# A change to a kernel

A Trainium2 kernel in raw Bass. Each change is traced through the code before it is run; then its result is given, and at the end why.

## The inputs

From the reference program:

~~~python
D_MODEL = 1024
BATCH = 1
SEQ = 512
DEPTH = 1
N_META = 16
EPS = 1e-6
ATT_HEADS = 8
ATT_HEAD_DIM = 64
ATT_WIDTH = ATT_HEADS * ATT_HEAD_DIM
Q_BLOCK = 128
HGRN_HEADS = 8
HGRN_K = 128
HGRN_V = 128
HGRN_KEY_WIDTH = HGRN_HEADS * HGRN_K
HGRN_WIDTH = HGRN_HEADS * HGRN_V
HGRN_CHUNK = 64
N_GROUPS = 4
EXPERTS_PER_GROUP = 8
N_EXPERTS = N_GROUPS * EXPERTS_PER_GROUP
TOP_K = 2
EXPERT_FF = 512
MOE_BLOCK = 128
IN_SIZES = (ATT_WIDTH, ATT_WIDTH, ATT_WIDTH, ATT_HEADS, HGRN_KEY_WIDTH, HGRN_KEY_WIDTH, HGRN_WIDTH, HGRN_WIDTH, D_MODEL, D_MODEL)
IN_WIDTH = sum(IN_SIZES)
D_FF = 2816
FOURIER_GROUPS = 8
FOURIER_GROUP_DIM = 64
D_FOURIER = FOURIER_GROUPS * FOURIER_GROUP_DIM
D_SCONV = 512
SCONV_WIDTH = 3
DN_HEADS = 4
DN_HEAD_DIM = 128
D_DN = DN_HEADS * DN_HEAD_DIM
DN_CONV_WIDTH = 3
CHUNK = 64
N_BRANCH = 3
PROJ_SIZES = (D_FOURIER, 3 * D_SCONV, 3 * D_DN, D_DN, 2 * DN_HEADS, 2 * DN_HEADS, N_BRANCH * D_MODEL)
_drawn_inputs = setup_inputs
def setup_inputs(seed=0):
    out = dict(first_inputs(seed))
    for name, value in second_inputs(seed + 1).items():
        if name != "x":
            out[name + "_2"] = value
    return out
def setup_inputs(seed=0):
    import zlib
    import numpy as np
    out = dict(_drawn_inputs(seed))
    spreads = {}
    factors = {'hgrn_norm_w': 3.416, 'b_router_group': 6.093, 'b_router_expert': 4.662, 'dn_norm_2': 3.91}
    for name, (base, spread) in spreads.items():
        noise = np.random.default_rng([zlib.crc32(name.encode()), seed]).standard_normal(out[name].shape)
        drawn = base * np.exp(spread * noise) if base else spread * noise
        out[name] = jnp.asarray(drawn.astype(out[name].dtype))
    for name, factor in factors.items():
        out[name] = (out[name] * factor).astype(out[name].dtype)
    return out
~~~

## The kernel

This version passes the check below. Parts that the changes do not touch are left out, as marked.

~~~python
from contextlib import ExitStack
import numpy as np
import concourse.bass as bass
from concourse import mybir
F32 = mybir.dt.float32
F32R = mybir.dt.float32r
I32 = mybir.dt.int32
U32 = mybir.dt.uint32
ALU = mybir.AluOpType
ACT = mybir.ActivationFunctionType
AX = mybir.AxisListType.X
MUL, ADD, SUB, MAX = ALU.mult, ALU.add, ALU.subtract, ALU.max
D, NM, S, L = 1024, 16, 512, 528
# ... lines 14 to 33 left out
    at, n = {}, 0
    for name, w in widths.items():
        at[name] = n
# ... lines 37 to 74 left out
    for n, (r0, r1) in enumerate(FOLD):
# ... lines 76 to 85 left out
    def next(self):
        self.n += 1
        return self.sem
# ... lines 89 to 91 left out
    def at(self, n):
        return self.sem, self.base + n
    def last(self):
        return self.sem, self.base + self.n
class Signals:
    def __init__(self, nc):
        self.nc, self.idle, self.open, self.count = nc, {}, [], 0
    def take(self, engine, name):
        idle = self.idle.setdefault(engine, [])
        if idle:
            sem, base = idle.pop(0)
        else:
            self.count += 1
            sem, base = self.nc.alloc_semaphore(f"{engine}_{name}{self.count}"), 0
        s = Sig(sem, base, engine)
        self.open.append(s)
        return s
    def pe(self, name):
        return self.take("pe", name)
    def dve(self, name):
        return self.take("dve", name)
    def act(self, name):
        return self.take("act", name)
# ... lines 115 to 125 left out
class K:
    def __init__(self, nc, a, out):
        self.nc, self.a, self.out = nc, a, out
        self.P, self.V, self.A, self.G, self.SP = nc.tensor, nc.vector, nc.scalar, nc.gpsimd, nc.sync
        self.sig = Signals(nc)
        self.ps = nc.alloc_psum_tensor("ps", [128, 8, 512], F32).ap()
# ... lines 132 to 142 left out
        self.ident = self.con["id"]
        self.wf, self.wr = sb("wf", [128, 8, 8]), sb("wr", [128, 8, 36])
        self.hT = sb("hT", [128, 8, L])
        self.uT, self.ul = self.both("uT", [128, 8, L])
# ... lines 147 to 153 left out
        at = -(-self.nc.sbuf_base // 32) * 32
        x = st.enter_context(self.nc.sbuf_tensor(name, shape, F32)).ap() if st else self.sb(name, shape)
        return x, self.nc.alloc_sbuf_tensor_at(name + "r", shape, F32R, offset=at).ap()
    def at(self, name, shape, offset, dt=F32):
        return self.nc.alloc_sbuf_tensor_at(name, shape, dt, offset=offset).ap()
    def high(self, st, name):
        self.uh = st.enter_context(self.nc.sbuf_tensor(name, [128, 8, L], F32R)).ap()
    def mm(self, out, lhsT, rhs, start, stop):
        return self.P.matmul(out, lhsT, rhs, start=start, stop=stop, skip_group_check=True)
# ... lines 163 to 171 left out
    def take(self, *banks):
        for value in dict.fromkeys(v for b in banks for v in self.until[b]):
            self.P.wait_ge(*value)
        for b in banks:
            self.until[b] = ()
# ... lines 177 to 193 left out
    def take_back(self, n):
        first = len(self.slots) - n
# ... lines 196 to 213 left out
    def join(self, *sigs):
        for eng in (self.P, self.V, self.A, self.G):
            for s in sigs:
                eng.wait_ge(*s.last())
# ... lines 218 to 226 left out
def linear(k, b, w, x, r0, r1, first=None):
# ... lines 228 to 233 left out
def linear3(k, b, w, xh, xl, r0, r1, first=None, at=0):
    wh, wl = w
    n = len(wh)
    for t in range(n):
        if first:
            k.P.wait_ge(*first.at(at + t + 1))
        for p, (w, x) in enumerate(((wh, xh), (wh, xl), (wl, xh))):
            for j, (c0, c1) in enumerate(split(r0, r1)):
                ins = k.mm(k.ps[:, b + j, 0:c1 - c0], w[t], x[t][:, c0:c1],
                           t == 0 and p == 0, t == n - 1 and p == 2)
    return ins
def beside3(k, parts, banks, ws, xh, xl, r0, r1, t):
    ins = []
    k.P.wait_ge(*parts.high.at(t + 1))
    for b, (wh, wl) in zip(banks, ws):
# ... lines 249 to 252 left out
    for b, (wh, wl) in zip(banks, ws):
# ... lines 254 to 259 left out
class Norm:
    def __init__(self, k, r0, gathered=False):
        self.k, self.r0, self.n = k, r0, L - r0
        self.gathered = k.sig.dve("gathered") if gathered else None
        sig = k.sig
        self.square, self.sumsq, self.log, self.root = sig.act("square"), sig.pe("sumsq"), sig.act("log"), sig.act("root")
        self.scaled = sig.dve("scaled")
# ... lines 267 to 277 left out
    def sum_pe(self, m):
        k = self.k
        if m == 0:
            k.take(6, 7)
        k.P.wait_ge(*self.square.at(m + 1))
        for j, (c0, c1) in enumerate(split(self.r0, L)):
            ins = k.mm(k.ps[:, 6 + j, 0:c1 - c0], k.ones, k.sq[:, m % 2, c0:c1], m == 0, m == 7)
        ins.then_inc(self.sumsq.next(), 1)
        if m == 7:
            k.give((6, 7), self.log.at(1))
# ... lines 288 to 294 left out
    def gathered_pe(self):
        k = self.k
        k.take(6, 7)
        k.P.wait_ge(*self.gathered.at(7))
        for j, (c0, c1) in enumerate(split(0, self.n)):
            ins = k.mm(k.ps[:, 6 + j, 0:c1 - c0], k.ones, k.rb[:, c0:c1], True, True)
        ins.then_inc(self.sumsq.next(), 1)
        k.give((6, 7), self.log.at(1))
# ... lines 303 to 312 left out
        k.A.activation(rb, rb, ACT.Exp, scale=-0.5).then_inc(self.root.next(), 1)
    def scale_dve(self, x, w, out, m, *values):
        k = self.k
        after(k.V, *values)
        if m == 0:
            k.V.wait_ge(*self.root.at(1))
        k.V.scalar_tensor_tensor(out=out[:, m, self.r0:L], in0=x[:, m, self.r0:L], scalar=w[m],
                                 in1=k.rb[:, 0:self.n], op0=MUL, op1=MUL).then_inc(self.scaled.next(), 1)
    def high_act(self, parts, m):
        k, r0 = self.k, self.r0
        parts.high_act(k.uT[:, m, r0:L], k.uh[:, m, r0:L], self.scaled.at(m + 1))
    def low_dve(self, parts, m, *values):
        k, r0 = self.k, self.r0
        parts.low_dve(k.uT[:, m, r0:L], k.uh[:, m, r0:L], k.ul[:, m, r0:L], m, *values)
class Entry:
    def __init__(self, k, r0, gains, y, hi, lo, ahead):
        self.k, self.r0, self.n, self.gains, self.W = k, r0, L - r0, gains, ahead
        self.y, self.hi, self.lo = y, hi, lo
        sig = k.sig
# ... lines 332 to 342 left out
        k.V.scalar_tensor_tensor(out=self.lo[:, m, c], in0=k.hT[:, m, c], scalar=self.gains[m],
                                 in1=self.hi[:, m, c].bitcast(F32), op0=MUL, op1=SUB).then_inc(self.parts.low.next(), 1)
# ... lines 345 to 355 left out
    def sum_pe(self):
        k, b = self.k, 6 if self.r0 == 0 else 7
        banks = tuple(range(b, 8))
        k.take(*banks)
        k.P.wait_ge(*self.gathered.at(7))
        for j, (c0, c1) in enumerate(split(self.r0, L)):
            ins = k.mm(k.ps[:, b + j, 0:c1 - c0], k.ones, self.y[:, 0, c0:c1], True, True)
        ins.then_inc(self.sumsq.next(), 1)
        k.give(banks, self.log.at(1))
# ... lines 365 to 372 left out
        k.A.activation(rb, rb, ACT.Exp, scale=-0.5).then_inc(self.root.next(), 1)
class Split:
    def __init__(self, k, name):
        self.k, self.place, self.size, self.before = k, [], [], {}
        self.cast, self.rest, self.used = k.sig.act("cast" + name), k.sig.dve("rest" + name), k.sig.pe("used" + name)
# ... lines 378 to 393 left out
    def rest_dve(self, i):
        if i < len(self.place):
            self.k.V.wait_ge(*self.cast.at(i + 1))
            high, low = self.halves(i)
            self.k.V.tensor_tensor(low, self.part(i), high.bitcast(F32), SUB).then_inc(self.rest.next(), 1)
# ... lines 399 to 403 left out
        self.before[i] = j
# ... lines 405 to 407 left out
    def halves_pe(self, i):
        self.k.P.wait_ge(*self.rest.at(i + 1))
        n = self.size[i] // 128
        return [[h[:, 128 * t:128 * t + 128] for t in range(n)] for h in self.halves(i)]
class Parts:
    def __init__(self, k, name):
        self.k, self.high, self.low = k, k.sig.act("high" + name), k.sig.dve("low" + name)
# ... lines 415 to 418 left out
        V, h = self.k.V, h.bitcast(F32)
# ... lines 420 to 442 left out
    def act(self, W):
        k = self.k
        for m in range(8):
            self.n.square_act(k.hT, m, k.ld_h[m // 2].last())
        W.cast_act(0)
        W.cast_act(1)
        self.n.root_act()
        for m in range(8):
            self.n.high_act(self.parts, m)
    def pe(self):
        for m in range(8):
            self.n.sum_pe(m)
    def dve(self, read, W):
        k = self.k
        W.rest_dve(0)
        W.rest_dve(1)
        for m in range(10):
            if m < 8:
                self.n.scale_dve(k.hT, [k.vec["mix"][:, i:i + 1] for i in range(8)], k.uT, m, k.ld_h[m // 2].last())
            if m >= 2:
                self.n.low_dve(self.parts, m - 2, read.at(m - 1))
class Attention:
# ... lines 465 to 467 left out
        self.k, self.norm, self.parts, self.oaT = k, norm, parts, oaT
# ... lines 469 to 472 left out
        self.prob, self.probT = sb("P", [128, 3, L]), sb("PT", [128, 3, 5, 128])
        self.sm = sb("sm", [128, 3, 4])
        sig = k.sig
# ... lines 476 to 484 left out
        self.W = Split(k, "a")
        k.lend(*k.both("amore", [128, 3, SLOT], st))
        self.bank = {}
# ... lines 488 to 493 left out
    def pe(self):
        k, P = self.k, self.k.P
        P.wait_ge(*k.ld_wf.last())
        self.bank["forget"] = b = k.pair()
        for t in range(8):
            P.wait_ge(*self.norm.scaled.at(t + 1))
            for j, (c0, c1) in enumerate(split(0, L)):
                ins = k.mm(k.ps[0:8, b + j, 0:HF], k.wf[:, t, :], k.uT[:, t, c0:c1], t == 0, t == 7)
            ins.then_inc(self.forget.next(), 1)
        k.give((b, b + 1), self.gate_dve.at(1))
        self.project_pe(0)
        for n in range(len(self.TODO) + 2):
            if n < len(self.TODO):
                if n % 8 == 3 and n < 24:
                    self.project_pe(n // 8 + 1)
                self.score_pe(n)
            if 1 <= n <= len(self.TODO):
                self.turn_pe(n - 1)
            if n >= 2:
                self.value_pe(n - 2)
    def project_pe(self, p):
        k, W = self.k, self.W
        uh, ul = tiles(k.uh, 8), tiles(k.ul, 8)
        w = W.halves_pe(3 * p)
        self.bank["q", p] = b = k.pair()
        linear3(k, b, w, uh, ul, NM, L, None if p else self.parts.low).then_inc(W.used.next(), 1)
# ... lines 520 to 522 left out
        linear3(k, b, w, uh, ul, 0, L).then_inc(W.used.next(), 1)
# ... lines 524 to 526 left out
        linear3(k, b, w, uh, ul, 0, L).then_inc(W.used.next(), 1)
        k.give((b, b + 1), self.vd_out.at(p + 1))
        self.bank["vturn", p] = b = k.pair()
        P = k.P
# ... lines 531 to 537 left out
    def score_pe(self, n):
        k, P = self.k, self.k.P
# ... lines 540 to 550 left out
        k.mm(k.ps[:, b + 1, 0:128], k.ident, k.con["tri"], False, True).then_inc(self.score.next(), 1)
        k.give((b, b + 1), self.exp.at(n + 1))
    def turn_pe(self, n):
        k, P = self.k, self.k.P
# ... lines 555 to 562 left out
        k, P = self.k, self.k.P
# ... lines 564 to 576 left out
    def act(self):
        k, A = self.k, self.k.A
# ... lines 579 to 584 left out
        A.activation(f1, f1, ACT.Exp, scale=-1.0).then_inc(g.next(), 1)
        A.wait_ge(*g.last())
        A.activation(f1, f1, ACT.Ln, bias=1.0).then_inc(g.next(), 1)
        self.project_act(0)
        for n in range(len(self.TODO) + 2):
# ... lines 590 to 599 left out
            if 1 <= n <= len(self.TODO):
                m = n - 1
                A.wait_ge(*self.turned.at(m + 1))
                A.copy(self.probT[0:NM, m % 3, 0, :], k.ps[0:NM, self.bank["turn", m] + 1, 0:128]).then_inc(
                    self.turn_act.next(), 1)
            if n >= 2 and (n - 2) % 8 == 7:
                p = (n - 2) // 8
                A.wait_ge(*self.value.at(n - 1))
                A.copy(self.oaT[:, p, :], k.ps[:, 6, :]).then_inc(self.o_out.next(), 1)
    def score_view(self, b, q):
        return self.k.ps[:, b:b + 2, :].rearrange("p a c -> p (a c)")[:, 512 - NM - 128 * q:640]
    def project_act(self, p):
        k, A, i = self.k, self.k.A, p % 2
        W = self.W
# ... lines 614 to 622 left out
        A.copy(two(self.vd), k.wide(self.bank["v", p])).then_inc(self.vd_out.next(), 1)
# ... lines 624 to 626 left out
        A.copy(self.va[0:NM, i, 0, :], k.ps[0:NM, b + 1, 0:128]).then_inc(self.v_out.next(), 1)
    def dve(self):
        k, V = self.k, self.k.V
# ... lines 630 to 669 left out
        k, V, i = self.k, self.k.V, p % 2
# ... lines 671 to 683 left out
class Branch:
# ... lines 685 to 687 left out
        sig = k.sig
        self.prod = sig.pe("bprod")
        self.sigm, self.mixed = sig.act("bsigm"), sig.dve("bmixed")
        self.part, self.chunk, self.bank = {}, {}, {}
    def load(self, W, m):
        k = self.k
        self.W = W
# ... lines 695 to 697 left out
    def pe(self, m, pair):
        k, P = self.k, self.k.P
        wh, wl = self.W.halves_pe(self.part[m])
# ... lines 701 to 718 left out
    def act(self, m):
        k, A, i = self.k, self.k.A, self.part[m]
        self.W.ahead_act(i)
        for _ in range(7):
            yield 1
        k.table(ACT.Tanh)
        A.wait_ge(*self.W.used.at(i + 1))
        A.activation(self.gt[:, m % 2, :], k.ps[:, self.bank["gate", m], :], ACT.Tanh,
                     scale=0.5).then_inc(self.sigm.next(), 1)
        for _ in range(4):
            yield 1
    def dve(self, m):
        k, V = self.k, self.k.V
        self.W.ahead_dve(self.part[m])
        for _ in range(11):
            yield 1
        V.wait_ge(*self.sigm.at(m + 1))
        V.wait_ge(*self.prod.at(m + 1))
        if m == 0:
            V.wait_ge(*k.spilled.last())
        V.scalar_tensor_tensor(out=k.hT[:, m, NM:L], in0=self.gt[:, m % 2, :], scalar=1.0,
                               in1=k.ps[:, self.bank["prod", m], :], op0=ADD, op1=MUL).then_inc(self.mixed.next(), 1)
# ... lines 741 to 752 left out
class Hgrn:
# ... lines 754 to 764 left out
        sig = k.sig
        self.vd, self.vd_out, self.vturn = k.sq[:, 1, :], sig.act("hvd"), sig.pe("hvturn")
        self.lvl, self.diag = sig.pe("hlevel"), sig.pe("hdiag")
        self.kturn, self.kv, self.o_pe, self.sum = sig.pe("hkturn"), sig.pe("hkv"), sig.pe("ho"), sig.pe("hsum")
# ... lines 769 to 778 left out
        self.W, self.part = W, part
        self.bank = {}
# ... lines 781 to 802 left out
    def pe(self):
        fill = Fill()
        for h in range(10):
            fill.rest += ([self.project_pe(h)] if h < 8 else []) + [self.branch.pe(m, self.pair) for m in BESIDE[h]]
            for n in range(8 if h else 0):
                if h < 9:
                    self.level_pe(h - 1, n)
                fill(STEPS[h][0])
                if h >= 2:
                    self.output_pe(h - 2, n)
                fill(STEPS[h][1])
            fill(1000)
    def product_pe(self, n, h, r0, free):
        k, W = self.k, self.W
        wh, wl = W.halves_pe(self.part[n, h])
        self.bank[n, h] = b = self.pair()
# ... lines 819 to 828 left out
        k, P = self.k, self.k.P
# ... lines 830 to 841 left out
        k, P, i = self.k, self.k.P, h % 2
# ... lines 843 to 866 left out
    def output_pe(self, h, beat):
        k, P, i, i3 = self.k, self.k.P, h % 2, h % 3
# ... lines 869 to 887 left out
        if beat == 6:
            self.bank["sum", h] = b = self.row()
            P.wait_ge(*self.o_sq.at(h + 1))
            k.mm(k.ps[:, b, :], k.ones, k.sq[:, 0, 0:S], True, True).then_inc(self.sum.next(), 1)
            k.give((b,), self.o_log.at(h + 1))
    def act(self):
        A, lbv = self.k.A, self.lbv
# ... lines 895 to 921 left out
    def project_act(self, h):
        k, A, i, i3 = self.k, self.k.A, h % 2, h % 3
# ... lines 924 to 938 left out
        A.copy(two(self.vd), k.wide(self.bank["v", h])).then_inc(self.vd_out.next(), 1)
# ... lines 940 to 946 left out
        A.copy(self.vv[0:NM, i3, 0, :], k.ps[0:NM, b + 1, 0:128]).then_inc(self.v_out.next(), 1)
        yield 1
    def level_act(self, h, n):
        A, i = self.k.A, h % 2
# ... lines 951 to 962 left out
    def turn_act(self, h):
        k, A, i = self.k, self.k.A, h % 2
        A.wait_ge(*self.kturn.at(h + 1))
        A.copy(self.kdt[:, i, 1:5, :].rearrange("p a c -> p (a c)"), k.ps[:, 4, :])
        A.copy(self.kdt[0:NM, i, 0, :], k.ps[0:NM, 5, 0:128]).then_inc(self.kdt_out.next(), 1)
    def output_act(self, h, n):
        k, A, i = self.k, self.k.A, h % 2
# ... lines 970 to 972 left out
        if n == 7:
            k.table(ACT.Ln)
            A.wait_ge(*self.sum.at(h + 1))
# ... lines 976 to 978 left out
            A.activation(rb, k.ps[:, self.bank["sum", h], :], ACT.Ln, bias=k.eps[:, 0:1], scale=1.0 / 128).then_inc(
# ... lines 980 to 983 left out
        k, V = self.k, self.k.V
# ... lines 985 to 1014 left out
        k, V, W, i = self.k, self.k.V, self.W, h % 2
# ... lines 1016 to 1041 left out
        k, V, i = self.k, self.k.V, h % 2
# ... lines 1043 to 1093 left out
        k, V, i, i3 = self.k, self.k.V, h % 2, h % 3
# ... lines 1095 to 1114 left out
class MixOut:
    def __init__(self, k, st, oh, oh_at, gt, nrm, W):
        self.k, self.oh, self.oh_at, self.gt, self.nrm, self.W = k, oh, oh_at, gt, nrm, W
# ... lines 1118 to 1120 left out
        sig = k.sig
# ... lines 1122 to 1125 left out
        self.bank = {}
    def product_pe(self, i, xh, xl, r0, first, free):
        k = self.k
        w = self.W.halves_pe(i)
        self.bank[i] = b = k.pair()
        linear3(k, b, w, tiles(xh, 8), tiles(xl, 8), r0, r0 + S, first).then_inc(self.W.used.next(), 1)
        k.give((b, b + 1), free)
    def pe(self):
        k = self.k
        for m in range(8):
            self.product_pe(2 * m, k.uh, k.ul, NM, None, self.sigm.at(m + 1))
            self.product_pe(2 * m + 1, self.oH, self.oL, 0, None if m else self.po.low, self.gated.at(m + 1))
        for m in range(8):
            self.product_pe(16 + m, k.uh, k.ul, NM, None if m else self.pm.low, self.h_out.at(m + 1))
        k.P.wait_ge(*k.ld_wr.last())
        self.lg_bank = b = k.pair()
        for m in range(0, 4, 2):
            self.logits_pe(m)
        self.nrm.gathered_pe()
        for m in range(4, 8, 2):
            self.logits_pe(m)
        k.give((b, b + 1), self.lg_out.at(2))
# ... lines 1148 to 1159 left out
        k, A, W = self.k, self.k.A, self.W
# ... lines 1161 to 1182 left out
        k, V, W = self.k, self.k.V, self.W
# ... lines 1184 to 1215 left out
def block1(k):
    loads = [k.ld_vec, k.ld_con, k.ld_wf, k.ld_wr]
    with ExitStack() as st:
        k.high(st, "buh")
        oaT = st.enter_context(k.nc.sbuf_tensor("oaT", [128, 4, S], F32)).ap()
        with ExitStack() as st2:
            first = FirstNorm(k)
# ... lines 1223 to 1256 left out
        norm = Norm(k, NM, True)
# ... lines 1258 to 1265 left out
class Route:
    def __init__(self, k, st, mix, nxt):
        self.k, self.mix, self.norm, self.nxt = k, mix, mix.nrm, nxt
# ... lines 1269 to 1282 left out
        self.xT, self.hT = sb("exT", [128, 2, 8, 64]), sb("ehT", [128, 2, 4, 64])
# ... lines 1284 to 1286 left out
        sig = k.sig
# ... lines 1288 to 1292 left out
        self.summed = sig.dve("rsummed")
# ... lines 1294 to 1297 left out
        self.bank = {}
    def pe(self):
        k, P = self.k, self.k.P
# ... lines 1301 to 1318 left out
        P.wait_ge(*self.summed.at(4))
        k.mm(k.ps[:, b, 32:128], k.ones, flat(self.pre[:, 0:3, :]), False, True)
        ins = k.mm(k.ps[:, b + 1, 0:32], k.ones, self.pre[:, 3, :], True, True)
# ... lines 1322 to 1346 left out
        A, ps, b = self.k.A, self.k.ps, self.bank["row", i]
# ... lines 1348 to 1351 left out
    def act(self):
        k, A = self.k, self.k.A
        self.norm.root_act()
        A.wait_ge(*self.tturn.at(1))
        A.copy(self.rt, k.ps[:, self.bank["lturn"] + 1, 0:4]).then_inc(self.rooted.next(), 1)
        A.wait_ge(*self.rooted.at(1))
        self.row_act(0)
        gd = self.g4[:, 2, :]
        k.table(ACT.Exp)
        A.wait_ge(*self.gdiff.at(1))
        A.activation(gd, gd, ACT.Exp).then_inc(self.gexp.next(), 1)
        self.row_act(1)
        self.row_act(2)
        v2 = self.s[:, 5, 0:4]
        A.wait_ge(*self.vdiff.at(1))
        A.activation(v2, v2, ACT.Exp).then_inc(self.vexp.next(), 1)
        self.row_act(3)
# ... lines 1369 to 1375 left out
        V, s, m = self.k.V, self.step, self.s[:, 3, 0:4]
# ... lines 1377 to 1382 left out
    def dve(self):
        k, V, mix, iota = self.k, self.k.V, self.mix, self.k.con["io"]
        for j in range(8):
            V.tensor_scalar(self.row[:, 64 * j:64 * j + 64], iota, 64.0 * j, None, ADD)
        V.tensor_scalar(self.io, iota, -1.0, 64.0, MUL, ADD).then_inc(self.step.next(), 1)
        V.wait_ge(*self.norm.root.at(1))
        for h, lgT in enumerate((self.lgT, self.lgT2)):
            V.wait_ge(*mix.logits.at(7 + h))
            p = slice(64 * h, 64 * h + 36)
            V.tensor_tensor(lgT, k.ps[p, mix.lg_bank, :], k.rb[p, 0:S], MUL).then_inc(self.lg_out.next(), 1)
        self.choose_dve()
        self.place_dve()
    def choose_dve(self):
        k, V, s = self.k, self.k.V, self.step
# ... lines 1397 to 1428 left out
        V.scalar_tensor_tensor(out=ee, in0=oh[:, 0], scalar=-BIG, in1=ee, op0=MUL, op1=ADD).then_inc(s.next(), 1)
# ... lines 1430 to 1446 left out
        V.tensor_copy(self.pre[:, 0, :], e2[:, 0, :]).then_inc(self.summed.next(), 1)
        for i in range(1, 4):
            V.wait_ge(*self.summed.last())
            V.tensor_tensor(self.pre[:, i, :], self.pre[:, i - 1, :], e2[:, i, :], ADD).then_inc(self.summed.next(), 1)
        self.expert_dve()
    def expert_dve(self):
        k, V, s = self.k, self.k.V, self.step
# ... lines 1454 to 1458 left out
    def place_dve(self):
        k, V, s = self.k, self.k.V, self.step
        oh, iota, b = self.oh, k.con["io"], self.bank["rank"]
        f = lambda j: self.s[:, j, :]
        nob, end = self.nb[:, 1, :], self.nb[:, 2, :]
# ... lines 1464 to 1479 left out
        V.tensor_tensor_scan(end, k.ones[:, 0:32], nob, 0.0, MUL, ADD).then_inc(s.next(), 1)
# ... lines 1481 to 1483 left out
        V.tensor_tensor(nob, end, nob, SUB).then_inc(s.next(), 1)
# ... lines 1485 to 1488 left out
        V.scalar_tensor_tensor(out=f(6), in0=f(9), scalar=-64.0, in1=f(6), op0=MUL, op1=ADD).then_inc(s.next(), 1)
# ... lines 1490 to 1524 left out
        V.tensor_copy(self.ov[:, 0:1], end[0:1, 31:32]).then_inc(self.blocks.next(), 1)
class Experts:
# ... lines 1527 to 1566 left out
    def pe(self):
        self.rows_pe(0)
        for e in range(NE + 1):
            if e < NE:
                self.product_pe("in", e, self.xT[:, e % 2], self.chunk_in(e), 4, self.x_out.at(e + 1), self.into,
                                self.steps(e), self.prod.at(e + 1))
                if e == 0:
                    self.nxt.meta_pe()
            else:
                for n in self.steps(e)[0:3]:
                    self.to_pe(n)
            if e + 1 < NE:
                self.rows_pe(e + 1)
            if e:
                self.turn_pe(e - 1)
                for n in self.steps(e)[3:]:
                    self.to_pe(n)
                self.product_pe("out", e - 1, self.hT[:, (e - 1) % 2], self.chunk_out(e - 1), 2, self.h_out.at(e),
                                self.outof, (), self.y_act.at(e), self.y_dve.at(e))
# ... lines 1586 to 1628 left out
    def act(self):
        k, A = self.k, self.k.A
        self.rows_act(0)
        for e in range(NE + 1):
# ... lines 1633 to 1646 left out
            if e:
# ... lines 1648 to 1651 left out
                A.copy(self.yb[q % 2][p:p + 64, 0:512], k.ps[0:64, self.bank("out", e - 1), :]).then_inc(
                    self.y_act.next(), 1)
                if p:
                    A.wait_ge(*self.y_dve.at(e))
                    A.wait_ge(*self.y_act.at(e))
                    A.copy(self.yh[q % 2], self.yb[q % 2]).then_inc(self.high.next(), 1)
    def rows_act(self, e):
# ... lines 1659 to 1662 left out
        A.copy(self.xT[:, e % 2].rearrange("p a c -> p (a c)"), k.ps[:, self.bank("x", e), :]).then_inc(
            self.x_out.next(), 1)
    def dve(self):
        k, V = self.k, self.k.V
        gates, pair = self.route.gates, self.route.pair
        for e in range(NE + 1):
# ... lines 1669 to 1686 left out
            if e:
# ... lines 1688 to 1691 left out
                if p:
                    V.tensor_scalar(self.to[:, q % 2, :], self.route.row, pair[:, q:q + 1], None, ALU.is_equal).then_inc(
                        self.ones.next(), 1)
                    V.wait_ge(*self.high.at(q + 1))
                    V.tensor_tensor(self.yl[q % 2], self.yb[q % 2], self.yh[q % 2].bitcast(F32), SUB).then_inc(
                        self.low.next(), 1)
    def add_dve(self, n):
        k, h = self.k, self.k.hT[:, n % 8, NM:L]
        k.V.wait_ge(*self.comb.at(n + 1))
        if n >= 8:
            k.V.wait_ge(*self.added.at(n - 7))
        k.V.tensor_tensor(h, h, k.ps[:, self.bank("to", n), :], ADD).then_inc(self.added.next(), 1)
# ... lines 1704 to 1717 left out
class Overflow:
    def __init__(self, k, st, route):
# ... lines 1720 to 1727 left out
        self.picked, self.moved, self.gated, self.summed = sem("picked"), sem("moved"), sem("gated"), sem("summed")
        self.silu, self.got, self.spread = sem("silu"), sem("got"), sem("spread")
        self.there = [sem(f"weights{c}") for c in range(6)]
    def run(self, count, *before):
        k, nc = self.k, self.k.nc
        with nc.If(count > 0):
            k.join(*before)
            for s in before:
                k.SP.wait_ge(*s.last())
# ... lines 1737 to 1752 left out
    def sp(self, e):
        k, SP = self.k, self.k.SP
        for c in range(4):
            SP.dma_start(self.wo[:, c, :], k.a["w_ein"][bass.ds(e, 1), c].rearrange("a p m -> (a p) m")).then_inc(
                self.there[c].landing(), 16)
        for c in range(2):
            SP.wait_ge(*self.into.at(c + 1))
            SP.dma_start(self.wo[:, c, :], k.a["w_eout"][bass.ds(e, 1), c].rearrange("a p m -> (a p) m")).then_inc(
# ... lines 1761 to 1767 left out
    def pe(self):
# ... lines 1769 to 1793 left out
        P.wait_ge(*self.summed.at(2))
# ... lines 1795 to 1797 left out
    def act(self):
        k, A = self.k, self.k.A
        A.wait_ge(*self.into.at(4))
        A.activation(self.hb[:, 0, :], k.ps[0:64, 1, :], ACT.Silu).then_inc(self.silu.next(), 1)
    def dve(self, j):
# ... lines 1803 to 1816 left out
        for c in range(2):
            V.tensor_copy(self.yb[:, 512 * c:512 * c + 512], k.ps[0:64, 4 + c, :]).then_inc(self.summed.next(), 1)
# ... lines 1819 to 1822 left out
        ins.then_inc(self.summed.next(), 1)
class BlockEnd:
# ... lines 1825 to 1851 left out
    def meta_pe(self):
        k = self.k
        k.take(7)
# ... lines 1855 to 1866 left out
    def act(self, added, W):
        k, A = self.k, self.k.A
        k.table(ACT.Ln)
        A.wait_ge(*self.small.at(6))
        A.copy(k.uh[:, :, 0:NM], self.um).then_inc(self.mhigh.next(), 1)
        for m in range(8):
            A.wait_ge(*added.at(4 * NE - 7 + m))
            A.activation(k.uh[:, m, NM:L], k.hT[:, m, NM:L], ACT.Copy, scale=k.fin[:, 1, m:m + 1]).then_inc(
                self.parts.high.next(), 1)
            if m == 3:
                W.cast_act(3)
            if m >= 3:
                self.square_act(m - 3)
        for m in range(5, 8):
            self.square_act(m)
# ... lines 1882 to 1884 left out
    def dve(self, exp, W):
# ... lines 1886 to 1888 left out
        add = lambda m: exp.add_dve(4 * NE - 8 + m)
        V.wait_ge(*self.mhigh.at(1))
        V.tensor_tensor(self.lo[:, :, 0:NM], um, k.uh[:, :, 0:NM].bitcast(F32), SUB).then_inc(self.mlow.next(), 1)
# ... lines 1892 to 1898 left out
        W.rest_dve(3)
# ... lines 1900 to 1908 left out
    def low_dve(self, m):
        k = self.k
        k.V.wait_ge(*self.parts.high.at(m + 1))
        k.V.scalar_tensor_tensor(out=self.lo[:, m, NM:L], in0=k.hT[:, m, NM:L], scalar=k.fin[:, 1, m:m + 1],
                                 in1=k.uh[:, m, NM:L].bitcast(F32), op0=MUL, op1=SUB).then_inc(self.parts.low.next(), 1)
    def pe(self, exp):
        self.exp = exp
        for m in range(6):
            exp.to_pe(4 * NE - 8 + m)
# ... lines 1918 to 1922 left out
    def sum_pe(self):
        k = self.k
        k.take(6)
        k.P.wait_ge(*self.gathered.at(8))
        k.mm(k.ps[:, 6, :], k.ones, self.acc, True, True).then_inc(self.sumsq.next(), 1)
        k.give((6,), self.log.at(1))
# ... lines 1929 to 1958 left out
def experts(k, mix, free, kept):
    W = Split(k, "f1")
    end = BlockEnd(k)
    with ExitStack() as st:
        route = Route(k, st, mix, end)
        end.constants_dve()
# ... lines 1965 to 1968 left out
        with ExitStack() as st2:
            exp = Experts(k, st2, route, 10, free, end, W)
            k.join(*route.rows)
# ... lines 1972 to 1974 left out
            for eng in (k.P, k.V, k.A, k.G, k.SP):
# ... lines 1976 to 1984 left out
    k.high(k.st, "uh")
    end.pe(exp)
    end.act(exp.added, W)
    end.dve(exp, W)
    k.sig.close(kept + end.sigs + W.sigs + [exp.comb])
    return end, W, [s.last() for s in exp.sigs]
# ... lines 1991 to 1993 left out
class Ffn:
    NT = [8, 8, 6]
    def __init__(self, k, st, name, r0, norm, W, w_fi, w_fo, gain1, nxt, free):
        self.k, self.r0, self.norm, self.w_fi, self.w_fo = k, r0, norm, w_fi, w_fo
        self.gain1, self.nxt = gain1, nxt
        sb = lambda n, shape, dt=F32: st.enter_context(k.nc.sbuf_tensor(n + name, shape, dt)).ap()
        sb("ful", [128, 8, L], F32R)
        self.ul = norm.lo
        self.hh, self.hl = sb("fhh", [128, 10, L], F32R), sb("fhl", [128, 10, L], F32R)
        self.sg = sb("fsg", [128, 2, L])
        self.W = W
        k.lend(*k.both("fmore" + name, [128, 3, SLOT], st), *free, last=True)
        self.post = Norm(k, r0, True)
        self.ph = Parts(k, "fh")
        self.silu, self.prod = k.sig.act("fsilu"), k.sig.dve("fprod")
# ... lines 2009 to 2014 stand in the diff
        return 24 * g + 2 * j
    def out(self, g, m):
        return 24 * g + 2 * self.NT[g] + m
    def acc(self, b):
# ... lines 2019 to 2021 left out
    def sp(self):
        k, W = self.k, self.W
        for g in range(3):
            for j in range(self.NT[g]):
# ... lines 2026 to 2028 left out
            n = 128 * self.NT[g]
# ... lines 2030 to 2035 left out
    def first_pe(self):
        k, norm = self.k, self.norm
        uh, ul = tiles(k.uh, 8), tiles(self.ul, 8)
# ... lines 2039 to 2042 left out
        for t in range(8):
            norm.between_pe(t)
            if t == 0:
                ws = [self.W.halves_pe(i) for i in range(3)]
            ins = beside3(k, norm.parts, banks, ws, uh, ul, self.r0, L, t)
        for i in range(3):
            ins[i].then_inc(self.W.used.next(), 1)
            self.give(banks[i], (self.mixed if i == 1 else self.rooted).at(i // 2 + 1))
    def fourth_pe(self):
        k, norm, W = self.k, self.norm, self.W
# ... lines 2053 to 2061 stand in the diff
        self.bank[3] = b = 6
        k.turn += 1
        for j in (1, 0):
            k.take(b + j)
            c = slice(HF * j, HF * j + HF)
            for t in range(8):
                for p, (w, x) in enumerate(((wh, uh), (wh, ul), (wl, uh))):
# ... lines 2069 to 2071 left out
    def pe(self):
        k, r0 = self.k, self.r0
        uh, ul = tiles(k.uh, 8), tiles(self.ul, 8)
        self.first_pe()
        self.fourth_pe()
        for g in range(3):
            nt = self.NT[g]
            for j in range(nt):
                for x in range(2):
# ... lines 2081 to 2083 left out
                    w = self.W.halves_pe(i)
                    self.bank[i] = b = k.pair(4)
                    linear3(k, b, w, uh, ul, r0, L).then_inc(self.W.used.next(), 1)
                    self.give(b, (self.mixed if x else self.rooted).at(8 * g + j + 1))
            for m in range(8):
                i = self.out(g, m)
                w = self.W.halves_pe(i)
                self.bank[i] = b = k.pair(4 if g < 2 else 3)
                hs = [(8 * g + x) % 10 for x in range(nt)]
                linear3(k, b, w, [self.hh[:, x, :] for x in hs], [self.hl[:, x, :] for x in hs],
                        r0, L, None if m else self.ph.low, 8 * g).then_inc(self.W.used.next(), 1)
# ... lines 2095 to 2101 stand in the diff
        for g in range(3):
            for j in range(self.NT[g]):
                i, n = self.place(g, j), 8 * g + j
                W.ahead_act(i, 3)
                k.table(ACT.Silu)
                k.A.wait_ge(*self.rooted.at(n + 1))
                s = self.sg[:, n % 2, r0:L]
                k.A.activation(s, s, ACT.Silu).then_inc(self.silu.next(), 1)
                self.ph.high_act(s, self.hh[:, n % 10, r0:L], self.prod.at(n + 1))
            for m in range(8):
# ... lines 2112 to 2114 left out
                if g == 2 and m:
                    self.post.square_act(k.uT, m - 1, self.y.at(16 + m))
                    if nxt and m >= 6:
                        nxt.W.cast_act(m - 6)
        self.post.square_act(k.uT, 7, self.y.at(24))
        if nxt:
            nxt.W.cast_act(2)
        self.post.root_act()
        if nxt:
            for m in range(8):
                nxt.high_act(m, self.added)
# ... lines 2126 to 2131 stand in the diff
        for g in range(3):
            for j in range(self.NT[g]):
                i, n = self.place(g, j), 8 * g + j
                W.ahead_dve(i)
                s = self.sg[:, n % 2, r0:L]
# ... lines 2137 to 2143 left out
                V.wait_ge(*self.silu.at(n + 1))
                V.tensor_tensor(self.row(s), self.acc(self.bank[i + 1]), self.row(s), MUL).then_inc(self.mixed.next(), 1)
                V.wait_ge(*self.mixed.last())
                V.tensor_tensor(self.row(s), self.row(s), rb, MUL).then_inc(self.prod.next(), 1)
# ... lines 2148 to 2153 stand in the diff
                if nxt and g == 2 and m == 7:
                    nxt.W.rest_dve(0)
                V.wait_ge(*W.used.at(i + 1))
                dst, src = self.row(y[:, m, r0:L]), self.acc(self.bank[i])
                if g == 0:
                    V.tensor_copy(dst, src).then_inc(self.y.next(), 1)
                else:
                    V.wait_ge(*self.y.at(8 * g - 7 + m))
                    V.tensor_tensor(dst, src, dst, ADD).then_inc(self.y.next(), 1)
# ... lines 2163 to 2171 stand in the diff
            if nxt and m:
                nxt.low_dve(m - 1)
        if nxt:
            nxt.low_dve(7)
            nxt.W.rest_dve(3)
            for m in range(1, 8):
                nxt.gather_dve(m)
    def add_dve(self, m):
        k, V, r0 = self.k, self.k.V, self.r0
        h = k.hT[:, m, r0:L]
        V.wait_ge(*self.post.scaled.at(m + 1))
        V.scalar_tensor_tensor(out=h, in0=k.uT[:, m, r0:L], scalar=0.5, in1=h, op0=MUL, op1=ADD).then_inc(
            self.added.next(), 1)
# ... lines 2185 to 2191 stand in the diff
def ffn(k, name, r0, norm, W, g1, nxt, kept, free, ahead=None):
    with ExitStack() as st:
        f = Ffn(k, st, name, r0, norm, W, "w_fi" + name, "w_fo" + name, gain(k, g1), nxt, free)
        f.sp()
        if ahead:
            ahead()
        f.pe()
        f.act()
# ... lines 2200 to 2206 stand in the diff
    return f
def conv_dve(V, out, xb, w, step, *values):
    after(V, *values)
    V.tensor_scalar(out, xb[:, 0:L], w[0], None, MUL).then_inc(step.next(), 1)
# ... lines 2211 to 2214 left out
class Decays:
# ... lines 2216 to 2229 left out
    def pe1(self, W, i, xh, xl):
        k, P = self.k, self.k.P
        w = W.halves_pe(i)
        self.bank["row"] = b = k.pair()
        linear3(k, b, w, xh, xl, 0, L).then_inc(W.used.next(), 1)
# ... lines 2235 to 2299 left out
class ConvFourier:
    def __init__(self, k, st, norm, gains, sc, fo, dec):
# ... lines 2302 to 2316 left out
        self.scaled = sig.dve("scaled")
# ... lines 2318 to 2321 left out
        self.part = {c: n + (n > 3) for n, c in enumerate(order)}
# ... lines 2323 to 2330 left out
    def first_pe(self):
# ... lines 2332 to 2336 left out
        ws = [W.halves_pe(i) for i in range(3)]
        for t in range(8):
            ins = beside3(k, norm.parts, banks, ws, tiles(norm.hi, 8), tiles(norm.lo, 8), 0, L, t)
        for i, out in enumerate((self.f_out, self.b_out, self.c_out)):
            ins[i].then_inc(W.used.next(), 1)
            k.give((banks[i], banks[i] + 1), out.at(1))
    def pe(self):
# ... lines 2344 to 2346 left out
        for j in range(4):
            for x in (3, 0, 1, 2) if j else (2,):
                w = W.halves_pe(self.part[j, x])
                self.bank[j, x] = b = k.pair()
                linear3(k, b, w, xh, xl, 0, L).then_inc(W.used.next(), 1)
                k.give((b, b + 1), (self.b_out, self.c_out, self.x_raw, self.f_out)[x].at(j + 1))
            if j == 0:
                self.norm.sum_pe()
# ... lines 2355 to 2384 left out
    def act(self):
        k, A = self.k, self.k.A
        W = self.W
        for j in range(4):
# ... lines 2389 to 2393 left out
            A.copy(two(self.uf[:, i, 0:L]), k.wide(self.bank[j, 3])).then_inc(self.f_out.next(), 1)
# ... lines 2395 to 2398 left out
            A.copy(two(self.bt[:, i]), k.wide(self.bank[j, 0])).then_inc(self.b_out.next(), 1)
            W.ahead_act(part[1])
            A.wait_ge(*W.used.at(part[1] + 1))
            A.copy(two(self.ct[:, i]), k.wide(self.bank[j, 1])).then_inc(self.c_out.next(), 1)
# ... lines 2403 to 2414 left out
        for j in range(4):
# ... lines 2416 to 2418 left out
            A.copy(self.cq[:, j % 2, :], k.ps[:, self.bank["big", j] + 1, 0:LF]).then_inc(self.q_out.next(), 1)
    def dve(self):
# ... lines 2421 to 2425 left out
        for j in range(4):
# ... lines 2427 to 2470 left out
            for m in (2 * j, 2 * j + 1):
                V.scalar_tensor_tensor(out=k.uT[:, m, :], in0=k.hT[:, m, :], scalar=self.gains[m], in1=rb, op0=MUL,
                                       op1=MUL).then_inc(self.scaled.next(), 1)
# ... lines 2474 to 2493 left out
class Gates:
# ... lines 2495 to 2510 left out
    def gate_pe(self, what, m, pair, free):
        k, W = self.k, self.W
        wh, wl = W.halves_pe(self.part[what, m])
# ... lines 2514 to 2532 left out
    def pe(self, m, pair):
        k, c = self.k, self.chunk[m]
        yield from self.gate_pe("f", m, pair, self.sigm.at(3 * m + 1))
        yield from self.gate_pe("s", m, pair, self.sigm.at(3 * m + 2))
        w = k.chunk(c)
        k.P.wait_ge(*k.there(c))
        yield from self.out_pe("F", m, tiles(kt(w[:, 0:512], 4), 4), self.fo, 0, pair, self.f_out.at(m + 1))
        yield from self.out_pe("S", m, tiles(kt(w[:, 512:1024], 4), 4), self.sc, NM, pair, self.s_mul.at(m + 1))
        yield from self.gate_pe("d", m, pair, self.sigm.at(3 * m + 3))
# ... lines 2542 to 2602 left out
class DeltaNet:
# ... lines 2604 to 2681 left out
    def at(self, x, d, n):
        return x[:, d, C2 * n:C2 * n + C2]
# ... lines 2684 to 2691 left out
    def pe(self):
        k, P = self.k, self.k.P
        fill = Fill()
        fill.rest.append(self.project_pe(0))
        fill(1000)
        P.wait_ge(*self.lv_there.at(16))
        for h in range(4):
            fill.rest += self.stream(h, self.z_pe, lambda m: self.gates.pe(m, self.beside), self.project_pe)
            self.prepare_pe(h, fill)
            self.decay_pe(h, fill)
            for m in range(1, 7):
                self.invert_pe(h, m, fill)
            for d in range(2):
                self.solve_pe(h, d)
                fill(2)
            for step in range(NC2):
                for d in range(2):
                    self.step_pe(h, step, d, fill)
            self.finish_pe(h, fill)
            fill(1000)
    def product_pe(self, n, h, r0, free):
        k, W = self.k, self.W
        wh, wl = W.halves_pe(self.weights[n, h])
# ... lines 2715 to 2910 left out
    def row_act(self, n, h, x):
        k, A = self.k, self.k.A
        A.wait_ge(*self.W.used.at(self.weights[n, h] + 1))
        A.copy(two(self.xb[:, x, 1:L + 1]), k.wide(self.bank[n, h])).then_inc(self.x_out.next(), 1)
# ... lines 2915 to 2971 left out
    def prepare_act(self, h, fill):
# ... lines 2973 to 2979 left out
        A.copy(two(self.KK[:, 0, :]), self.row(self.bank["kk", h, 0])).then_inc(self.kk_out.next(), 1)
        fill(4)
    def decay_act(self, h, fill):
# ... lines 2983 to 2993 left out
        for d in range(2):
            fill(5)
            A.wait_ge(*self.turn0.at(2 * h + d + 1))
            A.copy(two(self.T[:, d, :]), self.row(self.bank["t", h, 0, d])).then_inc(self.t_out.next(), 1)
    def invert_act(self, h, m, fill):
        k, A = self.k, self.k.A
        for d in range(2):
# ... lines 3001 to 3004 left out
            A.copy(two(self.P1[:, d, :]), self.row(self.bank["mm1", h, m, d])).then_inc(self.p1_out.next(), 1)
        fill(3)
        for d in range(2 if m < 6 else 0):
# ... lines 3008 to 3010 left out
            A.copy(two(self.T[:, d, :]), self.row(self.bank["t", h, m, d])).then_inc(self.t_out.next(), 1)
    def solve_act(self, h, d):
# ... lines 3013 to 3018 left out
        A.copy(two(self.wT[:, d, :]), k.wide(self.bank["w", h, d])).then_inc(self.w_out.next(), 1)
    def step_act(self, h, step, d, fill):
# ... lines 3021 to 3025 left out
        if step < 3:
            A.wait_ge(*self.o_pe.at(12 * h + 2 * step + d + 1))
            A.copy(self.of[:, C2 * n:C2 * n + C2], k.ps[:, self.bank["o", h, step, d], 0:C2]).then_inc(
# ... lines 3029 to 3220 left out
class MixerEnd:
# ... lines 3222 to 3275 left out
    def act(self):
# ... lines 3277 to 3281 left out
        for m in range(8):
            W.ahead_act(m)
            if m % 2:
                A.wait_ge(*W.used.at(m + 1))
                A.copy(y[:, m, NM:L], k.ps[:, self.bank["o", m], :]).then_inc(self.y_act.next(), 1)
# ... lines 3287 to 3337 left out
    def add_dve(self, m):
        k, V = self.k, self.k.V
        V.wait_ge(*self.post.scaled.at(m + 1))
        if m == 0:
            V.wait_ge(*self.h_back.at(16))
        h = k.hT[:, m, NM:L]
        V.tensor_tensor(h, h, self.gb[:, m, NM:L], ADD).then_inc(self.added.next(), 1)
def mixer(k, norm, nxt, kept):
    with ExitStack() as st:
# ... lines 3347 to 3370 left out
        end = MixerEnd(k, st, dn, gates, net, gain(k, 3), nxt)
# ... lines 3372 to 3388 left out
def layout(i):
# ... lines 3390 to 3418 left out
    wa, wh = ktiles(i["w_attn_out"][0]), ktiles(i["w_hgrn_out"][0])
# ... lines 3420 to 3455 left out
def program(nc, a, out):
# ... lines 3457 to 3470 left out
    for s in f.sent:
        k.SP.wait_ge(*s.last())
# ... lines 3473 to 3484 left out
~~~

## The check

Each version is built for the chip and then run in the instruction-level simulator with its race detector on. The run must end, and the outputs must be finite and agree with the reference within bounds. A version can fail by a data race, a semaphore race, a deadlock, NaN or inf, wrong values, a read of memory that it has not written, or a refusal by the build. The simulator fills memory that was never written with NaN and refuses most reads of bytes that still belong to an earlier tile. The race detector takes semaphore waits and drains, with what follows from them, as order. Queue order serves between TensorE's matmuls and transposes, except in the row-tile case below; on another engine it does not order a compute instruction's write after an earlier compute instruction's read, whatever the distance. It also counts as data races, when nothing orders them, two engines on one PSUM bank and 32-partition quadrant, reads included; two matmuls from different row tiles of one tiling mode into one bank and quadrant; and two Pool instructions in which different Q7 cores both read or both write the same 16 partitions, the cores being counted from each operand's start partition. A wait on an engine's compute instruction covers its earlier compute instructions. Most reads of SBUF or PSUM bytes last written under another tensor's name are refused, padding included.

## Change 1, to the kernel above

~~~diff
--- before.py
+++ after.py
@@ -2009,6 +2009,8 @@
         self.rooted, self.mixed = k.sig.dve("frooted"), k.sig.dve("fmixed")
         self.y, self.added = k.sig.dve("fy"), k.sig.dve("fadded")
         self.sent = [k.sig.dma(f"out{m}") for m in range(8)] if nxt is None else []
+        self.halved, self.joined, self.summed = k.sig.dve("fhalved"), k.sig.pe("fjoined"), k.sig.act("fsummed")
+        self.half = self.sg[:, 0, 0:128]
         self.sigs = [self.added] if nxt is None else [self.added, nxt.parts.low, nxt.gathered, nxt.square]
         self.bank = {}
     def place(self, g, j):
@@ -2053,9 +2055,14 @@
         uh, ul = tiles(k.uh, 8), tiles(self.ul, 8)
         if self.r0:
             self.bank[3] = b = k.pair(4)
-            linear3(k, b, W.halves_pe(3), uh, ul, self.r0, L).then_inc(W.used.next(), 1)
+            wh, wl = W.halves_pe(3)
+            for t in range(8):
+                if t == 4:
+                    norm.sum_pe()
+                for p, (w, x) in enumerate(((wh, uh), (wh, ul), (wl, uh))):
+                    ins = k.mm(k.ps[:, b, 0:S], w[t], x[t][:, NM:L], t == 0 and p == 0, t == 7 and p == 2)
+            ins.then_inc(W.used.next(), 1)
             self.give(b, self.mixed.at(2))
-            norm.sum_pe()
             return
         norm.sum_pe()
         wh, wl = W.halves_pe(3)
@@ -2095,7 +2102,27 @@
                 k.give((b, b + 1), self.y.at(8 * g + m + 1))
                 if g == 0 and m == 2 and r0 == 0:
                     self.norm.mean_pe()
+        if self.nxt is not None:
+            self.post.gathered_pe()
+            return
+        first = [self.bank[self.out(2, m)] + j for m in (5, 6, 7) for j in range(2)]
+        self.end = [b for b in first if b < 6][0:4]
+        for m in range(3):
+            self.keep_pe(m)
         self.post.gathered_pe()
+        self.keep_pe(3)
+        for m in range(4):
+            k.P.wait_ge(*self.halved.at(1))
+            k.P.wait_ge(*self.post.scaled.at(m + 1))
+            k.mm(k.ps[:, self.end[m], 0:S], self.half, k.uT[:, m, NM:L], False, True).then_inc(self.joined.next(), 1)
+    def keep_pe(self, m):
+        k, b = self.k, self.end[m]
+        k.take(b)
+        k.mm(k.ps[:, b, 0:S], k.ident, k.hT[:, m, NM:L], True, False)
+    def sum_act(self, m):
+        k = self.k
+        k.A.wait_ge(*self.joined.at(m + 1))
+        k.A.copy(k.hT[:, m, NM:L], k.ps[:, self.end[m], 0:S]).then_inc(self.summed.next(), 1)
     def act(self):
         k, r0, W, nxt = self.k, self.r0, self.W, self.nxt
         self.norm.root_act()
@@ -2126,6 +2153,9 @@
                 nxt.square_act(m)
                 if m == 5:
                     nxt.W.cast_act(3)
+        else:
+            for m in range(4):
+                self.sum_act(m)
     def dve(self):
         k, r0, V, W, y, nxt = self.k, self.r0, self.k.V, self.W, self.k.uT, self.nxt
         rb = self.row(k.rb[:, 0:L - r0])
@@ -2148,6 +2178,9 @@
                 self.ph.low_dve(s, self.hh[:, n % 10, r0:L], self.hl[:, n % 10, r0:L], n)
                 if g == 1 and r0 == 0:
                     self.norm.late_dve(j)
+            if nxt is None and g == 2:
+                V.wait_ge(*self.ph.high.at(sum(self.NT)))
+                V.tensor_scalar(self.half, k.ident, 0.5, None, MUL).then_inc(self.halved.next(), 1)
             for m in range(8):
                 i = self.out(g, m)
                 W.ahead_dve(i)
@@ -2163,9 +2196,16 @@
                     if g == 2 and m >= 2:
                         self.post.gather_dve(m - 1)
         self.post.gather_dve(7)
-        if nxt:
-            nxt.W.rest_dve(1)
-            nxt.W.rest_dve(2)
+        if nxt is None:
+            for m in range(8):
+                self.post.scale_dve(y, self.gain1, y, m, self.y.at(17 + m))
+                if m == 6:
+                    self.add_dve(4)
+            for m in range(5, 8):
+                self.add_dve(m)
+            return
+        nxt.W.rest_dve(1)
+        nxt.W.rest_dve(2)
         for m in range(8):
             self.post.scale_dve(y, self.gain1, y, m, self.y.at(17 + m))
             self.add_dve(m)
@@ -2185,7 +2225,7 @@
     def out_sp(self):
         k, SP = self.k, self.k.SP
         for m in range(8):
-            SP.wait_ge(*self.added.at(m + 1))
+            SP.wait_ge(*(self.summed.at(m + 1) if m < 4 else self.added.at(m - 3)))
             SP.dma_start(k.out[:, m, :], k.hT[:, m, NM:L]).then_inc(self.sent[m].landing(), 16)
 def gain(k, j):
     return [k.vec["g"][:, 8 * j + i:8 * j + i + 1] for i in range(8)]
@@ -2200,7 +2240,7 @@
         f.dve()
         if nxt is None:
             f.out_sp()
-            k.join(f.added)
+            k.join(f.added, f.summed)
         else:
             k.G.wait_ge(*f.y.last())
     k.sig.close(kept + f.sent + (nxt.sigs + nxt.W.sigs if nxt else []))
~~~

### Trace

1. The hunks in order.
 - Ffn.__init__: new signals `halved` (DVE), `joined` (PE), `summed` (ACT), and view `half = sg[:, 0, 0:128]`.
 - fourth_pe, r0 branch: linear3 is unrolled and `norm.sum_pe()` moves to before t = 4.
 - pe tail: for nxt None, four banks `end`, identity matmuls of hT[0..3], then half-identity matmuls of uT[0..3]; new `keep_pe`, `sum_act`.
 - act tail: four PSUM to hT copies.
 - dve: `half` is written before the g = 2 outputs; the tail scales all eight tiles and adds only 4..7.
 - out_sp waits on `summed` or `added`; the join gains `f.summed`.

2. fourth_pe. The old call ran t 0..7, p 0..2 into ps[:, b+j]. Is one bank enough for the new form? Entry.sum_pe takes only bank 7 when r0 is nonzero, while its loop runs `split(self.r0, L)`, so a 512-wide range gives one chunk. The new columns NM:L and 0:S match it. Start is at t=0, p=0 and stop at t=7, p=2, as before; the last `ins` is the t=7 matmul, not one from sum_pe, so `used` rises after the group ends. The group goes to bank b and the sum to another bank: three pairs precede b, and b = 6 leaves 7 for the sum. A zero region is one bank, so the sum's first_mm does not clear the open group.

3. Can the earlier sum_pe hang? It waits `gathered.at(7)`, made by DVE in the preceding stage. Neither of the two orders lets DVE's gather depend on `used` of part 3, and halves_pe(3) was waited before the sum already. Does `self.give(b, mixed.at(2))`, now after sum_pe, drop the log wait on bank 7 if it covers both banks? Its body is left out. Even then, mixed 2 follows the first rooted product on DVE; the normalised rb that these products use comes from the log on ACT. The wait on mixed 2 carries the log with it.

4. `half` and the old content of sg slot 0. Slot 0 was last used by n = 20 and slot 1 by n = 21. DVE's write needs order after ACT's read in high_act(20) and after its own read in low_dve(20). `V.wait_ge(*self.ph.high.at(sum(self.NT)))` waits 8+8+6 = 22. High 22 is ACT's cast for n = 21, later than high 21, so ACT's reads are covered. ACT issues it after `self.prod.at(n + 1)` = 22, and DVE's prod 22 comes after low_dve(20) in DVE's stream. Hence low(20) -> prod 22 -> high 22 -> the write. low_dve(21) reads slot 1 only, which `half` does not touch. Slot 0's columns 0..15, unwritten while r0 = 16, are now filled by the same tensor_scalar before PE reads them. The name is unchanged.

5. Banks of `end`. g = 2 outputs use `k.pair(3)`, so m = 5, 6, 7 hold the three pairs inside 0..5 in some rotation, for example 0, 2, 4. `first` is then [0,1,2,3,4,5] and `end` [0,1,2,3]: the pair of m = 5 and the pair of m = 6. Their give is `self.y.at(8 * g + m + 1)`, so 22 and 23. keep_pe(0), (1) wait y 22, and (2), (3) wait y 23. DVE's read of the m = 7 accumulator may overlap the keeps, but the bank differs. No two open groups share a bank.

6. The accumulating pairs. Keep: `k.ident, k.hT[:, m, NM:L], True, False` sets bits on all 512 columns and 128 partitions. Join: start False adds half.T @ uT, that is 0.5*uT. The intervening gathered matmul has first_mm in bank 6 only. Operands are all fp32 in SBUF, the output is fp32 in one bank of 512, which TensorE allows. The sum equals hT + 0.5*uT, the formula add_dve used.

7. Who makes hT[0..3] and uT[0..3] ready? hT was last written by DVE before this ffn; PE's wait for y 22 covers earlier DVE work. uT: scale_dve raises `scaled`, and the join loop waits `self.post.scaled.at(m + 1)` for m = 0..3, plus halved 1. scale_dve(0) waits root 1, which follows ACT's squares of all uT tiles, so the in-place scaling does not cross ACT's reads.

8. ACT's write of hT[m]. `self.joined.at(m + 1)` covers both PE reads of hT[m], since keep m precedes join m on PE, and PE writes start and end in issue order, as the Trainium skill's TensorE page states. DVE's older accesses to hT are covered through scaled. ACT reading end[0] while PE writes end[1] touches different banks. ACT writes SBUF fp32 from PSUM, which is legal. Joined reaches 4, and four copies wait 1..4.

9. Does the end of the queues cycle? PE: keeps 0..2, gathered (waits gathered 7), keep 3, joins (wait scaled). DVE: gather 7, scale 0 waits root 1. ACT: root_act waits sumsq from gathered_pe, then sum_act waits joined. gathered 7 needs squares, not joins. The chain runs gathered, sumsq, root, scaled, joined, summed, with no edge back.

10. DVE tail counts. Scales 0..6, add 4 (scaled.at(5)), scale 7, adds 5, 6, 7 wait scaled 6, 7, 8. `added` goes 1 for tile 4, up to 4 for tile 7. out_sp: m = 0..3 wait summed 1..4; m = 4 waits added 1, m = 7 waits added 4. Every DMA follows its own tile. DVE and ACT write disjoint tiles 4..7 and 0..3.

11. Other ffn, where nxt is given: PE runs gathered_pe and returns; DVE runs the two rest_dve calls and the old loop. The three added signals stay at count 0 and no wait uses them. Each of the three keeps one incrementing engine and a base, so its reused semaphore meets only its own engine's increments. `k.join(f.added, f.summed)` waits 4 and 4, both reached. Signals.close is left out.

12. Weighing. No step ended in a fault. The riskiest access is DVE's write of `half` over sg slot 0 after its own low_dve(20) read; the high 22 wait, reached through ACT's wait on prod 22, closes it. Next is the reuse of output banks, closed by take on y 22 and 23. What remains is the unseen bodies of give and pair. The forecast is that the version passes.

Verdict before the run: it passes the check (chance of passing: 88 in 100).

### Result

The version passed the check.

## Why change 1 passed

A near version deadlocked:

~~~text
DeadlockException: Deadlock detected!
simulate(): machine quiescent with 11 timeline(s) still parked — deadlock:
  The program has branches, so an instruction said to be still to come may never run.
  Core 0: DVE is stuck at I-24784 (TensorScalarPtr, kernel.py:2183): act_casth41 (Sem147) is 103 and must be >= 105. Everything found on this core that adds to it has run; ACT I-24380 (TensorCopy, kernel.py:417) is the last in program order.
[cut]
~~~

From that version to this one:

~~~diff
--- before.py
+++ after.py
@@ -2180,5 +2180,5 @@
                     self.norm.late_dve(j)
             if nxt is None and g == 2:
-                V.wait_ge(*self.ph.high.at(24))
+                V.wait_ge(*self.ph.high.at(sum(self.NT)))
                 V.tensor_scalar(self.half, k.ident, 0.5, None, MUL).then_inc(self.halved.next(), 1)
             for m in range(8):
~~~

The easiest break is the wait before `half` overwrites slot 0 of `sg`. `NT = [8, 8, 6]`, so `self.ph.high` rises 22 times. The last product is n = 21, because `n = 8 * g + j` ends at 16 + 5. `V.wait_ge(*self.ph.high.at(sum(self.NT)))` asks for exactly 22.

High 22 follows ACT's wait on `self.prod.at(n + 1)` = 22. DVE issued prod 22 after low_dve(20), so both ACT's and DVE's reads of slot 0 are ordered before the write. low_dve(21) reads slot 1. PE reads `half` only after `halved` 1.

The near version waited for `high.at(24)`, as if every group had eight products. Its message shows DVE stuck at a TensorScalarPtr with `act_casth41` at 103 against 105. The gap of 2 is 24 − 22, and "Everything found on this core that adds to it has run". DVE stops before its part of the g = 2 outputs, so the kernel cannot end. The rule comes from the code's counts and the message: a wait above the total of increments is never met.

The trace in hindsight. The forecast was right. Step 4 decided it: it summed 8+8+6 = 22 and followed prod 22 to high 22 back to low_dve(20), which is the line the near version got wrong. One sentence of step 8 is false: PE reads hT[m] once, in keep m, since join m reads `self.half` and uT[m]; its conclusion that joined m + 1 covers that read still holds. The recount agrees: y 22 and 23 for m = 5 and 6, `added` 1 to 4 for tiles 4 to 7, `summed` and `joined` 1 to 4. Steps 2, 3 and 5 rest on left-out bodies of `split`, `pair` and `give`, and step 11 leaves `Signals.close` open. The pass settles those doubts for the simulator's check only; a run on the chip is not run.

To carry over. When a change adds a wait on the last value of a signal raised in groups of unequal size, sum the real group sizes rather than groups times the largest. Then check that this last increment also follows every earlier read of the buffer about to be reused.
